# A change to a kernel

A Trainium2 kernel in Tile. Each change is traced through the code before it is run; then its result is given, and at the end why.

## The inputs

From the reference program:

~~~python
D_MODEL = 1024
BATCH = 1
SEQ = 512
DEPTH = 2
CHUNK = 64
Q_BLOCK = 128
N_MIXERS = 2
MEM_LEN = 256
MEM_WIDTH = D_MODEL // 4
MEM_HEADS = 4
MEM_HEAD_DIM = MEM_WIDTH // MEM_HEADS
TOKEN_WIDTH = D_MODEL - MEM_WIDTH
MIX_WIDTH = TOKEN_WIDTH + MEM_WIDTH
DIFF_HEAD_DIM = 64
DIFF_HEADS = TOKEN_WIDTH // (2 * DIFF_HEAD_DIM)
DIFF_PROJ = 3 * TOKEN_WIDTH + MEM_WIDTH
GLA_HEADS = 4
GLA_V_DIM = TOKEN_WIDTH // GLA_HEADS
GLA_K_DIM = GLA_V_DIM // 2
GLA_GATE_RANK = 16
GLA_GATE_TAU = 16.0
GLA_PROJ = 2 * GLA_HEADS * GLA_K_DIM + 2 * TOKEN_WIDTH + GLA_GATE_RANK + MEM_WIDTH
REL_BUCKETS = 32
REL_MAX_DIST = 128
D_FF = ((8 * D_MODEL // 3 + 127) // 128) * 128
CONV_WIDTH = 3
EPS = 1e-6
N_DIFF_LAYERS = (DEPTH + N_MIXERS - 1) // N_MIXERS
N_GLA_LAYERS = DEPTH // N_MIXERS
kernel_name = 'hybrid_diffattn_gla_memxattn_convffn'
_drawn_inputs = setup_inputs
def setup_inputs(seed: int = 0) -> dict:
    key = jax.random.key(seed)
    ks = jax.random.split(key, 21)
    f32 = jnp.float32
    def nrm(k, shape, scale):
        return jax.random.normal(k, shape, f32) * scale
    def gain(k, shape):
        return 1.0 + 0.05 * jax.random.normal(k, shape, f32)
    return {
        'x': nrm(ks[0], (BATCH, SEQ, D_MODEL), 1.0),
        'mem': nrm(ks[1], (BATCH, MEM_LEN, D_MODEL), 1.0),
        'rel_bias': nrm(ks[2], (REL_BUCKETS, DIFF_HEADS), 0.5),
        'attn_norm': gain(ks[3], (DEPTH, D_MODEL)),
        'ffn_norm': gain(ks[4], (DEPTH, D_MODEL)),
        'mem_norm': gain(ks[5], (DEPTH, D_MODEL)),
        'w_in_diff': nrm(ks[6], (N_DIFF_LAYERS, D_MODEL, DIFF_PROJ), D_MODEL ** -0.5),
        'diff_qk_norm': gain(ks[7], (N_DIFF_LAYERS, 2, DIFF_HEAD_DIM)),
        'diff_lambda': nrm(ks[8], (N_DIFF_LAYERS, 4, DIFF_HEAD_DIM), 0.1),
        'diff_out_norm': gain(ks[9], (N_DIFF_LAYERS, 2 * DIFF_HEAD_DIM)),
        'w_in_gla': nrm(ks[10], (N_GLA_LAYERS, D_MODEL, GLA_PROJ), D_MODEL ** -0.5),
        'gla_gate_w': nrm(ks[11], (N_GLA_LAYERS, GLA_GATE_RANK, GLA_HEADS * GLA_K_DIM), GLA_GATE_RANK ** -0.5),
        'gla_gate_b': nrm(ks[12], (N_GLA_LAYERS, GLA_HEADS * GLA_K_DIM), 0.1),
        'gla_out_norm': gain(ks[13], (N_GLA_LAYERS, GLA_V_DIM)),
        'w_mem_kv': nrm(ks[14], (DEPTH, D_MODEL, 2 * MEM_WIDTH), D_MODEL ** -0.5),
        'mem_qk_norm': gain(ks[15], (DEPTH, 2, MEM_HEAD_DIM)),
        'w_out': nrm(ks[16], (DEPTH, MIX_WIDTH, D_MODEL), MIX_WIDTH ** -0.5),
        'w_up': nrm(ks[17], (DEPTH, D_MODEL, 2 * D_FF), D_MODEL ** -0.5),
        'conv_w': nrm(ks[18], (DEPTH, CONV_WIDTH, 2 * D_FF), CONV_WIDTH ** -0.5),
        'conv_b': nrm(ks[19], (DEPTH, 2 * D_FF), 0.02),
        'w_down': nrm(ks[20], (DEPTH, D_FF, D_MODEL), D_FF ** -0.5),
    }
def setup_inputs(seed=0):
    import zlib
    import numpy as np
    out = dict(_drawn_inputs(seed))
    spreads = {}
    factors = {'mem_norm': 8.0,
     'gla_gate_b': 3.493,
     'gla_out_norm': 12.316,
     'mem_qk_norm': 8.0,
     'conv_b': 2.956}
    for name, (base, spread) in spreads.items():
        noise = np.random.default_rng([zlib.crc32(name.encode()), seed]).standard_normal(out[name].shape)
        drawn = base * np.exp(spread * noise) if base else spread * noise
        out[name] = __import__('jax').numpy.asarray(drawn.astype(out[name].dtype))
    for name, factor in factors.items():
        out[name] = (out[name] * factor).astype(out[name].dtype)
    return out
~~~

## The kernel

This version passes the check below. Parts that the changes do not touch are left out, as marked.

~~~python
import math
from bisect import bisect
from collections import deque
from contextlib import ExitStack
from itertools import cycle
import concourse.bass as bass
import concourse.tile as tile
from concourse import mybir
from concourse._compat import with_exitstack
F32 = mybir.dt.float32
F32R = mybir.dt.float32r
I32 = mybir.dt.int32
AF = mybir.ActivationFunctionType
ALU = mybir.AluOpType
AX = mybir.AxisListType
PSUM = bass.MemoryType.PSUM
DRAM = bass.MemoryType.DRAM
D = 1024
S = 512
KT = D // 128
NB = S // 128
MEM = 256
DFF = 2816
NJ = 2 * DFF // 128
EPS = 1e-6
LAM_INIT = 0.8 - 0.6 * math.exp(-0.3 * 0)
WTILE = 1024
HALVES = (6, 5)
XS = 36
WB = 6
STEPS, FILL = (8, 16), (4.65, 1.95, 1.8)
TOGETHER = (((0, 2), (0, 0)), ((0, 3),), ((0, 1), (1, 1)), ((1, 2), (1, 0)), ((1, 3),))
NT = 3 * len(TOGETHER)
PREPARE, FINISH = {4: 2, 6: 3, 9: 4, 11: 5}, {6: 0, 8: 1, 11: 2, 13: 3, 16: 4}
MLOGITS, MVALUES = {2: 0, 3: 1, 5: 2, 6: 3}, {5: 0, 8: 1}
K8 = tuple(range(KT))
C4 = tuple(range(4))
PASS = ([[(c, (0, 1, 6, 7, 2)) for c in C4], [(c, (3, 4, 5)) for c in C4]],
        [[(c, (0, 1, 2, 6, 7)) for c in (0, 1, 2)] + [(3, (0, 1, 2))],
         [(c, (3, 4, 5)) for c in (0, 1, 2)] + [(3, (6, 7, 3, 4, 5))]])
def _pieces():
    plan = []
    def piece(key, name, i, ks, *ranges):
        plan.append((key, name, i, ks, ranges))
    for l in range(2):
        if l == 0:
            w = "w_in_diff"
            piece(("qk", 0), w, 0, K8, (0, 256), (768, 1024))
            piece(("vm", 0), w, 0, K8, (1536, 1792), (2304, 2560))
            piece(("kv", 0), "w_mem_kv", 0, K8, (0, 512))
            piece(("qk", 1), w, 0, K8, (256, 512), (1024, 1280))
            piece(("v", 1), w, 0, K8, (1792, 2304))
            piece(("qk", 2), w, 0, K8, (512, 768), (1280, 1536))
            piece(("kv", 1), "w_mem_kv", 1, K8, (0, 512))
        else:
            w = "w_in_gla"
            piece(("gm", 1), w, 0, K8, (2304, 2576))
            for c in range(5):
                piece(("g", c), w, 0, K8, (512 * c, min(512 * c + 512, 2304)))
        for i, part in enumerate(PASS[l]):
            for c, ks in part:
                piece(("o", l, i, c), "w_out", l, ks, (256 * c, 256 * c + 256))
        base = 0
        for nq in HALVES:
            for q in range(base, base + nq):
                piece(("ua", l, q), "w_up", l, K8, (256 * q, 256 * q + 256))
                piece(("ug", l, q), "w_up", l, K8, (DFF + 256 * q, DFF + 256 * q + 256))
            for c in range(4):
                piece(("dn", l, base, c), "w_down", l, tuple(range(2 * base, 2 * base + 2 * nq)),
                      (256 * c, 256 * c + 256))
            base += nq
    return plan
def _blocks():
    out = []
    for key, name, i, ks, ranges in _pieces():
        w = sum(b - a for a, b in ranges)
        step = WTILE // w
        out.append([(name, i, ks[j:j + step], ranges, w) for j in range(0, len(ks), step)])
    return out
class Filler:
    def __init__(self):
        self.q = deque()
        self.credit = 0.0
    def add(self, cost, fn):
        self.q.append((cost, fn))
    def mark(self, name):
        self.q.append((0.0, name))
    def _pop(self):
        cost, fn = self.q.popleft()
        if isinstance(fn, str):
            return fn
        fn()
        self.credit -= cost
        return None
    def fill(self, us):
        self.credit = min(self.credit, 0.0) + us
        while self.q and (self.credit > 0 or isinstance(self.q[0][1], str)):
            self._pop()
    def need(self, name):
        if any(fn == name for _, fn in self.q):
            credit = self.credit
            while self._pop() != name:
                pass
            self.credit = credit
    def flush(self):
        while self.q:
            self._pop()
        self.credit = 0.0
@with_exitstack
def trunk(ctx, tc, head_d, x_t, mem_t, wpack, cols_a_d, cols_d, conv_d, gate_d, rel_bias, diff_lambda, consts, onehot, out):
    nc = tc.nc
    mm = nc.tensor.matmul
    V, A, G = nc.vector, nc.scalar, nc.gpsimd
    perm = ctx.enter_context(tc.tile_pool(name="perm", bufs=1))
    xs = ctx.enter_context(tc.tile_pool(name="xs", bufs=1))
    wp = ctx.enter_context(tc.tile_pool(name="wp", bufs=2))
    cp = ctx.enter_context(tc.tile_pool(name="cp", bufs=4))
    ps = ctx.enter_context(tc.tile_pool(name="ps", bufs=2, space=PSUM))
    dr = ctx.enter_context(tc.tile_pool(name="dr", bufs=1, space=DRAM))
    ctx.enter_context(tc.manual_schedule(engines={mybir.EngineType.PE}))
    def bank(tag):
        return ps.tile([128, 512], F32, name=f"ps_{tag}", tag=tag)
    def xtile():
        return xs.tile([128, S], F32, name="xt", tag="xs", bufs=XS)
    def split_tiles(pool=None, tag="xs", bufs=XS):
        pool = pool or xs
        return (pool.tile([128, S], F32R, name=tag + "h", tag=tag, bufs=bufs),
                pool.tile([128, S], F32R, name=tag + "l", tag=tag, bufs=bufs))
    def small(name, bufs=None):
        return cp.tile([128, 16], F32, name=name, tag=name, bufs=bufs)
    def blk(b, w=128):
        return slice(w * b, w * b + w)
    C = perm.tile([128, 512], F32, name="C")
    ident = C[:, 0:128]
    MP, MF = C[:, 128:256].bitcast(I32), C[:, 256:384].bitcast(I32)
    ones = C[:, 384:512]
    eps = perm.tile([128, 1], F32, name="eps")
    V.memset(eps, EPS)
    def transpose(dst, src):
        n = src.shape[0]
        nc.tensor.transpose(dst, src, ident[:n, :n])
    fed = {}
    def in_turn(ins, *behind):
        key = "A" if ins.ins.engine == mybir.EngineType.Activation else "V"
        if fed:
            for prev in (fed.get(key),) + behind:
                if prev is not None:
                    tc.add_manual_dep(ins.ins, prev.ins.name, mybir.DependencyInfo(
                        mybir.DependencyClass.NoSync, mybir.DependencyReason.DATA), reason="in turn")
            fed[key] = ins
        return ins
    def tables(name):
        tc.keep_in_program_order(A.preload_act_table_set(name))
    def newton(v, y, t):
        in_turn(V.tensor_mul(t, y, y))
        V.scalar_tensor_tensor(t, t, -0.5, v, op0=ALU.mult, op1=ALU.mult)
        V.scalar_tensor_tensor(y, t, 1.5, y, op0=ALU.add, op1=ALU.mult)
# ... lines 158 to 174 left out
    at = [0]
    def split_weights(c, raw, hi, lo, pin=()):
        ins = A.copy(hi[:, c], raw[:, c]), V.tensor_sub(lo[:, c], raw[:, c], hi[:, c].bitcast(F32))
        if fed:
            in_turn(ins[0], fed.get("exp"))
            in_turn(ins[1], fed.get("sum"))
        else:
            for i in pin:
                tc.keep_in_program_order(ins[i])
    def raw_tile():
        return wp.tile([128, WTILE], F32, name="raw", tag="raw", bufs=3)
    def load_raw(raw, n):
        nc.sync.dma_start(raw[:, :n], wpack[at[0], :, :n])
        at[0] += 1
        return raw
# ... lines 190 to 192 left out
    def ahead():
        while len(raw_q) < 3 and done[0] + len(raw_q) < len(order):
            _, n, w = order[done[0] + len(raw_q)]
            raw_q.append(load_raw(raw_tile(), n * w))
    def make_block(raws=None, pin=()):
# ... lines 198 to 206 left out
        hi, lo = (wp.tile([128, WTILE], F32R, name=t, tag=t, bufs=WB) for t in ("whi", "wlo"))
# ... lines 208 to 211 left out
    used = [0]
    def weights(key, by_block=False):
        i = used[0]
        assert plan[i][0] == key, (plan[i][0], key)
        limit = first_of[i] + WB if by_block else first_of[min(i + 2, len(plan))]
        while done[0] < min(max(limit, first_of[i + 1]), len(order)):
            make_block()
        used[0] += 1
        parts, made[i] = made[i], None
        return parts
    def freed(i, k):
        if k in [sum(len(b[2]) for b in blocks[i][:j + 1]) - 1 for j in range(len(blocks[i]))] and done[0] < len(order):
            make_block(pin=(0, 1))
    def split(hi, lo, src, gain, turn=False):
        ins = (A.activation(hi, src, AF.Copy, scale=gain),
               V.scalar_tensor_tensor(lo, src, gain, hi.bitcast(F32), op0=ALU.mult, op1=ALU.subtract))
        if turn:
            in_turn(ins[0])
            in_turn(ins[1])
    F = Filler()
    def gemm(sh, sl, nb, key, w, evac, hook=None):
        got, open_ = [], {}
        piece = [q[0] for q in plan].index(key)
        def unit(b, k0, k1):
            if not got:
                got.extend(weights(key, True))
            if k0 == 0:
                open_[b] = bank("mm")[:, :w]
            p = open_[b]
            for k in range(k0, k1):
                hi, lo = got[k]
                mm(p, sh[k][:, blk(b)], hi, start=k == 0, stop=False)
                mm(p, sh[k][:, blk(b)], lo, start=False, stop=False)
                mm(p, sl[k][:, blk(b)], hi, start=False, stop=k == KT - 1)
                if b == nb - 1:
                    freed(piece, k)
            if k1 == KT:
                if hook is not None and b == 0:
                    hook()
                evac(b, open_.pop(b))
        for b in range(nb):
            for k in range(0, KT, 2):
                F.add(6 * w / 2370.0, lambda b=b, k=k: unit(b, k, k + 2))
    def product(p, parts, n, pairs, ids=None):
        ids = range(len(parts)) if ids is None else ids
        first, last = (ids[0], ids[-1]) if len(ids) == len(parts) else (0, len(parts) - 1)
        for i in ids:
            (hi, lo), (bh, bl) = parts[i], pairs[i]
            mm(p, hi[:, blk(n)], bh, start=i == first, stop=False)
            mm(p, hi[:, blk(n)], bl, start=False, stop=False)
            mm(p, lo[:, blk(n)], bh, start=False, stop=i == last)
    xT = [None] * KT
    xh, xl = [None] * KT, [None] * KT
    xres = dr.tile([KT, 128, S], F32, name="xres")
    bias_d = dr.tile([6, 640], F32, name="bias_d")
    cols_a = perm.tile([128, 32], F32, name="cols_a")
    cols = perm.tile([128, 26], F32, name="cols")
    cv = [perm.tile([128, 4, NJ], F32, name=f"cv{l}") for l in range(2)]
    nlam = perm.tile([128, 1], F32, name="nlam")
    kmT = [None, perm.tile([128, 2, MEM], F32, name="kmT1")]
    vm = [None, perm.tile([128, 2, MEM], F32, name="vm1")]
    r_x = perm.tile([128, 3, 4], F32, name="r_x")
    r_mem = perm.tile([128, 2], F32, name="r_mem")
    def col(i, t=cols):
        return t[:, i:i + 1]
# ... lines 277 to 284 left out
    def group_norm(pool, y, nb, ng, d, on_dve=False):
        ss = small("ss")
        for b in range(0, nb, 2):
            sq = xtile()[:, :2 * ng * d]
            A.activation(sq, y[:, b:b + 2].rearrange("p b n -> p (b n)"), AF.Square)
            V.reduce_sum(ss[:, b * ng:(b + 2) * ng], sq.rearrange("p (g d) -> p g d", d=d), axis=AX.X)
        r = rsqrt(ss[:, :nb * ng], nb * ng, 1.0 / d, on_dve)
        yv = y.rearrange("p b (g d) -> p (b g) d", d=d)
        V.tensor_mul(yv, yv, r.unsqueeze(2).to_broadcast([128, nb * ng, d]))
    def bias_rows(rb, oh, bs):
        for c in (slice(0, 512), slice(512, 640)):
            n = c.stop - c.start
            p = bank("lg")
            mm(p[:6, :n], rb, oh[:, c], start=True, stop=True)
            V.tensor_copy(bs[c.start // 512], p[:6, :n])
    def lam(lv, lp):
        l2 = small("l2", 1)[:, :2]
        lv4 = lv.rearrange("p (a c b) -> p a c b", a=2, c=2)
        V.tensor_mul(lp, lv4[:, :, 0], lv4[:, :, 1])
        V.reduce_sum(l2, lp, axis=AX.X)
        A.activation(l2, l2, AF.Exp)
        V.scalar_tensor_tensor(nlam, l2[:, 1:2], -LAM_INIT, l2[:, 0:1], op0=ALU.add, op1=ALU.subtract)
    tables("natural_log_exp_and_others")
    memT = [xtile() for _ in range(4)]
    first = [bank("mm"), bank("mm"), bank("sm"), bank("sm")]
    def squares(src, acc):
        sq = xtile()
        A.activation(sq, src, AF.Square)
        if acc[0] is not None:
            V.tensor_add(sq, sq, acc[0])
        acc[0] = sq
    def token_rsqrt(tag, sq, nb, y, on_dve=False):
        p = bank(tag)
        for b in range(nb):
            mm(p[:, b:b + 1], sq[:, blk(b)], ones[:, 0:1], start=True, stop=True)
        return rsqrt(p[:, :nb], nb, 1.0 / D, on_dve, y=y)
    def small_vectors():
        for c in (c_dq, c_mq(0), c_mq(1)):
            V.tensor_scalar_mul(c, c, 0.125)
        V.tensor_scalar_mul(c_do, c_do, 1.0 - LAM_INIT)
        for t in range(3):
            V.tensor_scalar_mul(c_go(t), c_go(t), 0.5)
        lam(lv, xtile()[:, 0:128].rearrange("p (a b) -> p a b", a=2))
    E = mybir.EngineType
    load = nc.sync.dma_start
    with tc.tile_pool(name="ini", bufs=1) as ip, tc.manual_schedule(engines={E.Activation, E.DVE, E.Pool, E.SP}):
        idle = ip.tile([128, 512], F32, name="idle")
        rb = ip.tile([32, 6], F32, name="rb")
        oh = ip.tile([32, 640], F32, name="oh")
# ... lines 334 to 339 left out
        raws = [ip.tile([128, WTILE], F32, name=f"raw{i}") for i in range(4)]
        for t in (blk(0, S // 2), blk(1, S // 2)):
            A.dma_start(raws[0][:, t], wpack[0, :, t])
        head = ip.tile([128, 32 + S], F32, name="head")
# ... lines 344 to 351 left out
        at[0] = 4
# ... lines 353 to 358 left out
        parts, acc, split_w = [], [None], [None]
        made.append(parts)
        done[0] = 4
        def operands(k):
            if k % 2 == 0:
                split_w[0] = [wp.tile([128, WTILE], F32R, name=n, tag=n, bufs=WB) for n in ("whi", "wlo")]
            c = blk(k % 2, S)
            hi, lo = split_w[0]
            xh[k], xl[k] = split_tiles()
            if k == 0:
                for t in (blk(0, S // 2), blk(1, S // 2)):
                    V.tensor_copy(hi[:, t], raws[0][:, t])
                V.tensor_sub(lo[:, c], raws[0][:, c], hi[:, c].bitcast(F32))
                for t in (blk(0, S // 2), blk(1, S // 2)):
                    split(xh[0][:, t], xl[0][:, t], xT[0][:, t], col(0, head))
            else:
                split(xh[k], xl[k], xT[k], col(k, head))
                split_weights(c, raws[k // 2], hi, lo)
            parts.append((hi[:, c], lo[:, c]))
            squares(xT[k], acc)
        operands(0)
        for k in range(KT):
# ... lines 381 to 386 left out
            if k == KT - 2:
                for j in range(4):
                    if j == 3:
                        token_rsqrt("lg", acc[0], NB, r_x[:, 0])
                    make_block(second)
                weights(("qk", 0), True)
                small_vectors()
                for c in range(2):
                    load(bias_d[:, 512 * c:min(512 * c + 512, 640)], bs[c])
            hi, lo = parts[k]
            terms = (xh[k], hi), (xh[k], lo), (xl[k], hi)
            full, left, right = slice(0, S), blk(0, S // 2), blk(1, S // 2)
            todo = [(b, i, full) for b in range(NB) for i in range(3)]
            if k == 0:
                todo = [(0, 0, left), (1, 0, left), (0, 0, right), (1, 0, right)] + sorted(
                    [u for u in todo if u[:2] not in ((0, 0), (1, 0))], key=lambda u: u[1])
            for b, i, t in todo:
                xp, w = terms[i]
                mm(first[b][:, t], xp[:, blk(b)], w[:, t], start=k == 0 and i == 0 and t is not right,
                   stop=k == KT - 1 and i == 2)
    load(C[:, 0:384], consts[:, 0:384])
    for i in range(4):
        load(memT[i], mem_t[i])
    for l in range(2):
        load(cv[l].rearrange("p a b -> p (a b)"), conv_d[l])
    mem_acc = [None]
    def mem_squares():
        for i in range(4):
            squares(memT[i], mem_acc)
        sq = mem_acc[0]
        V.tensor_add(sq[:, 0:256], sq[:, 0:256], sq[:, 256:512])
    def mem_kv(l):
        hs, ls = [None] * KT, [None] * KT
        km = [None]
        def operands(ks=range(KT)):
            if l == 0:
                mem_squares()
            if km[0] is None:
                km[0] = xtile().rearrange("p (b n) -> p b n", b=2)
            for k in ks:
                if k % 2 == 0:
                    mh, ml = split_tiles()
                c = blk(k % 2, 256)
                hs[k], ls[k] = mh[:, c], ml[:, c]
                split(hs[k], ls[k], memT[k // 2][:, c], c_mem(l, k))
        def ev(b, p):
            in_turn(A.activation(km[0][:, b], p[:, :256], AF.Copy, scale=r_mem[:, b:b + 1]))
            in_turn(A.activation(vm[l][:, b], p[:, 256:], AF.Copy, scale=r_mem[:, b:b + 1]))
        def keys(tag="lg"):
            F.need(f"kv{l}")
            p = bank(tag)
            for hp in range(2):
                for b in range(2):
                    transpose(p[:, 256 * hp + 128 * b:256 * hp + 128 * b + 128], km[0][:, b, blk(hp)])
            in_turn(A.activation(kmT[l].rearrange("p a b -> p (a b)"), p, AF.Copy, scale=c_mk(l)))
        gemm(hs, ls, 2, ("kv", l), 512, ev,
             (lambda: token_rsqrt("lg", mem_acc[0], 2, r_mem)) if l == 0 else None)
        F.add(0.0, lambda: group_norm(None, km[0], 2, 4, 64))
        F.mark(f"kv{l}")
        return operands, keys
    class MemAttn:
        def __init__(self, pool, l, qm, mix, on_dve):
            self.pool, self.l, self.qm, self.mix, self.on_dve = pool, l, qm, mix, on_dve
            self.live = {}
        def norm(self):
            group_norm(self.pool, self.qm, NB, 4, 64, self.on_dve)
        def queries(self):
            self.qT = [xtile() for _ in range(2)]
            for hp in range(2):
                p = bank("tp")
                for b in range(NB):
                    transpose(p[:, blk(b)], self.qm[:, b, blk(hp)])
                in_turn(A.activation(self.qT[hp], p, AF.Copy, scale=c_mq(self.l)))
        def logits(self, *blocks):
            banks = [(bank(tag), bank(tag)) for _, tag in zip(blocks, ("lg", "sm"))]
            for b, pl in zip(blocks, banks):
                for hp in range(2):
                    for j in range(2):
                        hh = blk(j, 64)
                        mm(pl[j][:, blk(hp, 256)], self.qT[hp][hh, blk(b)], kmT[self.l][hh, hp], start=True, stop=True)
            for b, pl in zip(blocks, banks):
                self.softmax(b, pl)
        def softmax(self, b, pl):
            sm, rc = small("smm")[:, :4], small("rcm")[:, :4]
            for j in range(2):
                nm = small("nmm")
                in_turn(V.tensor_reduce(nm[:, :2], pl[j].rearrange("p (a b) -> p a b", a=2), axis=AX.X, op=ALU.max,
                                        negate=True))
                pe = xtile()
                for hp in range(2):
                    A.activation(pe[:, blk(hp, 256)], pl[j][:, blk(hp, 256)], AF.Exp, bias=nm[:, hp:hp + 1],
                                 accum_out=sm[:, 2 * j + hp:2 * j + hp + 1])
                V.reciprocal(rc[:, blk(j, 2)], sm[:, blk(j, 2)])
                pv = pe.rearrange("p (a b) -> p a b", a=2)
                V.tensor_mul(pv, pv, rc[:, blk(j, 2)].unsqueeze(2).to_broadcast([128, 2, 256]))
                self.live[2 * b + j] = pe
        def turn(self, u):
            pe = self.live[u]
            pt = bank("tp")
            for t in range(4):
                transpose(pt[:, blk(t)], pe[:, blk(t)])
            pT = xtile()
            in_turn((V.tensor_copy if self.l or u % 2 == 0 else A.copy)(pT, pt))
            self.live[u] = pT
        def values(self, pair):
            if pair == 0:
                for hp in range(2):
                    self.mix[6 + hp] = split_tiles() if self.l else split_tiles(self.pool, "mx", 4)
            po = bank("sm")
            for b in range(2):
                pT = [self.live.pop(2 * (2 * pair + b) + j) for j in range(2)]
                for hp in range(2):
                    for kb in range(2):
                        for j in range(2):
                            mm(po[blk(j, 64), blk(2 * hp + b)], vm[self.l][:, kb, blk(2 * hp + j, 64)],
                               pT[j][:, blk(2 * hp + kb)], start=kb == 0, stop=kb == 1)
            for hp in range(2):
                mh, ml = self.mix[6 + hp]
                split(mh[:, blk(pair, 256)], ml[:, blk(pair, 256)], po[:, blk(hp, 256)], 1.0, True)
    def diff_layer(pool, mix, acc):
        r = r_x[:, 0]
        qm = pool.tile([128, NB, MEM], F32, name="qm", bufs=1)
        kmT[0] = pool.tile([128, 2, MEM], F32, name="kmT0", bufs=1)
        vm[0] = pool.tile([128, 2, MEM], F32, name="vm0", bufs=1)
        v0 = pool.tile([128, NB, 256], F32, name="v0", bufs=1)
        v12 = pool.tile([128, NB, 512], F32, name="v12", bufs=1)
        vs = [v0, v12[:, :, 0:256], v12[:, :, 256:512]]
        qk = {}
        def halves(d0, d1):
            def ev(b, p):
                in_turn(A.activation(d0[:, b], p[:, :256], AF.Copy, scale=r[:, b:b + 1]))
                in_turn(A.activation(d1[:, b], p[:, 256:], AF.Copy, scale=r[:, b:b + 1]))
            return ev
        def project_qk(pr):
            qk[pr] = (pool.tile([128, NB, 256], F32, name="qs", bufs=1),
                      pool.tile([128, NB, 256], F32, name="ks", bufs=1))
            gemm(xh, xl, NB, ("qk", pr), 512, halves(*qk[pr]))
            F.mark(f"qk{pr}")
        heads, pairs, scales = {}, {}, []
        def norms(pr, i):
            F.need(f"qk{pr}")
            group_norm(pool, qk[pr][i], NB, 4, 64)
        def prepare(h):
            pr, j = divmod(h, 2)
            t2 = []
            for src, g, nm in zip(qk[pr], (c_dq, c_dk), ("qT", "kT")):
                dst = pool.tile([128, S], F32, name=nm, bufs=3)
                p = bank("tp")
                for b in range(NB):
                    transpose(p[:, blk(b)], src[:, b, blk(j)])
                in_turn(A.activation(dst, p, AF.Copy, scale=g))
                t2.append(dst)
            if j == 0:
                pairs[pr] = dict(s2=small("smd").rearrange("p (m b) -> p m b", b=8), nm=small("nmd"), rc=small("rcd"))
            heads[h] = dict(q=t2[0], k=t2[1], v=vs[pr], j=j, left=NB)
        live = {}
        def members(t):
            pr, s = divmod(t, len(TOGETHER))
            out, at = [], 0
            for j, i in TOGETHER[s]:
                out.append((2 * pr + j, i, 4 * j + i, at))
                at += 128 * (i + 1)
            return pr, out, at
        def bias(h):
            bt = heads[h]["bt"] = pool.tile([128, S], F32, name="bt", bufs=2)
            src = bass.AP(tensor=bias_d.tensor, offset=bias_d[h].offset + 1, ap=[[1, 128], [1, 512]])
            nc.sync.dma_start(bt, src)
            G.memset(bt[0:64, 0:64], -1e30)
        def logits(t):
            pr, group, _ = members(t)
            P = pairs[pr]
            s2, nm, rc = P["s2"], P["nm"], P["rc"]
            for h, _, _, _ in group:
                if "bt" not in heads[h]:
                    bias(h)
            pls = bank("lg"), bank("lg")
            for h, i, _, at in group:
                nk = 128 * (i + 1)
                cuts = (0, nk) if i == 0 else (0, nk // 2, nk)
                for k0, k1 in zip(cuts, cuts[1:]):
                    for m in range(2):
                        hh = blk(m, 64)
                        mm(pls[m][:, at + k0:at + k1], heads[h]["q"][hh, blk(i)], heads[h]["k"][hh, k0:k1],
                           start=True, stop=True)
            e = xtile(), xtile()
            for m in range(2):
                for h, i, g, at in group:
                    c = slice(at, at + 128 * (i + 1))
                    n1 = nm[:, 8 * m + g:8 * m + g + 1]
                    in_turn(V.tensor_tensor_reduce(
                        out=e[m][:, c], in0=pls[m][:, c], in1=heads[h]["bt"][:, 127 + 128 * i::-1], scale=-1.0,
                        scalar=1e38, op0=ALU.add, op1=ALU.min, accum_out=n1))
                    fed["exp"] = A.activation(e[m][:, c], e[m][:, c], AF.Exp, scale=-1.0, bias=n1,
                                              accum_out=s2[:, m, g:g + 1])
            ids = sorted(g for _, _, g, _ in group)
            step = max(ids[-1] - ids[0], 1)
            b, lr = slice(ids[0], ids[-1] + 1, step), slice(8 + ids[0], 9 + ids[-1], step)
            V.reciprocal(rc[:, b], s2[:, 1, b])
            V.scalar_tensor_tensor(rc[:, lr], rc[:, b], nlam, s2[:, 0, b], op0=ALU.mult, op1=ALU.mult)
            for _, i, g, at in group:
                c = slice(at, at + 128 * (i + 1))
                fed["sum"] = V.scalar_tensor_tensor(e[1][:, c], e[1][:, c], rc[:, 8 + g:9 + g], e[0][:, c],
                                                    op0=ALU.mult, op1=ALU.add)
            live[t] = e[1]
        def turn(t):
            _, _, n = members(t)
            pt = bank("tp")
            for c in range(0, n, 128):
                transpose(pt[:, c:c + 128], live[t][:, c:c + 128])
            wT = xtile()
            in_turn(A.copy(wT[:, :n], pt[:, :n]))
            live[t] = wT
        def values(t):
            pr, group, _ = members(t)
            wT = live.pop(t)
            for h, i, _, at in group:
                H = heads[h]
                if "po" not in H:
                    F.need(f"v{pr}")
                    H["po"] = bank("sm")
                for kb in range(i + 1):
                    mm(H["po"][:, blk(i)], wT[:, at + 128 * kb:at + 128 * kb + 128], H["v"][:, kb, blk(H["j"])],
                       start=kb == 0, stop=kb == i)
                H["left"] -= 1
                if H["left"] == 0:
                    output(h, pairs[pr]["s2"][:, 0, 4 * H["j"]:4 * H["j"] + NB])
        def output(h, s0):
            po = heads[h]["po"]
            rs, ss, sq = small("rs0")[:, :NB], small("ss")[:, :NB], xtile()
            V.reciprocal(rs, s0)
            for b in range(NB):
                in_turn(A.activation(sq[:, blk(b)], po[:, blk(b)], AF.Square, scale=rs[:, b:b + 1],
                                     accum_out=ss[:, b:b + 1]))
            y, close = rsqrt(ss, NB, 1.0 / 128, later=True)
            def scale():
                close()
                V.tensor_mul(rs, rs, y)
                o = heads[h]["o"] = pool.tile([128, NB, 128], F32, name="o", bufs=2)
                in_turn(V.tensor_mul(o, po.rearrange("p (b d) -> p b d", d=128),
                                     rs.unsqueeze(2).to_broadcast([128, NB, 128])))
            scales.append(scale)
        def finish(h):
            p = bank("tp")
            for b in range(NB):
                transpose(p[:, blk(b)], heads[h]["o"][:, b])
            mh, ml = split_tiles()
            split(mh, ml, p, c_do, True)
            mix[h] = (mh, ml)
        qk[0] = (pool.tile([128, NB, 256], F32, name="qs", bufs=1),
                 pool.tile([128, NB, 256], F32, name="ks", bufs=1))
        ev = halves(*qk[0])
        for b in range(NB):
            ev(b, first[b])
        norms(0, 0)
        norms(0, 1)
        gemm(xh, xl, NB, ("vm", 0), 512, halves(v0, qm))
        F.mark("v0")
        ops0, keys0 = mem_kv(0)
        F.fill(12.0)
        prepare(0)
        F.fill(2.5)
        prepare(1)
        ops0()
        F.fill(5.0)
        ma = MemAttn(pool, 0, qm, mix, False)
        fed["on"] = None
        for t in range(NT + 3):
            if t == 0:
                project_qk(1)
                gemm(xh, xl, NB, ("v", 1), 512, lambda b, p: in_turn(A.activation(
                    v12[:, b], p, AF.Copy, scale=r[:, b:b + 1])))
                F.mark("v1")
                project_qk(2)
            if t == 4:
                ops1, keys1 = mem_kv(1)
            if 4 <= t < 8:
                ops1((2 * t - 8, 2 * t - 7))
            if t == 2:
                keys0("tp")
            if t == 14:
                keys1("tp")
            if t == 10:
                load_x(x_t)
                out_proj(0, mix, 0, None)
            if t == 16:
                rest = out_proj(0, mix, 1, acc, 5)
            f = FILL[bisect(STEPS, t)]
            new = t == 5
            if t in PREPARE and t > 4:
                prepare(PREPARE[t])
            if t < NT and not new:
                logits(t)
            if t in FINISH:
                finish(FINISH[t])
            if 0 <= t - 2 < NT:
                values(t - 2)
            if t < NT and new:
                logits(t)
            F.fill(f)
            if 0 <= t - 1 < NT:
                turn(t - 1)
            while scales:
                scales.pop()()
            if t - 1 in MLOGITS:
                ma.turn(2 * MLOGITS[t - 1])
            if t in MVALUES:
                ma.values(MVALUES[t])
            if t in MLOGITS:
                ma.logits(MLOGITS[t])
            if t == NT + 2:
                F.flush()
            if t == 0:
                F.need("v0")
                ma.norm()
            F.fill(f / 2)
            if t == 4:
                prepare(PREPARE[t])
            if t in (3, 7):
                norms((t + 1) // 4, 0)
                norms((t + 1) // 4, 1)
            F.fill(f / 2)
            if t - 1 in MLOGITS:
                ma.turn(2 * MLOGITS[t - 1] + 1)
            if t == 1:
                ma.queries()
            if t == NT + 2:
                finish(5)
        fed.clear()
        rest()
        F.flush()
    def gla_layer(pool, mix, acc):
        r = r_x[:, 2]
        qm = pool.tile([128, NB, MEM], F32, name="qm", bufs=1)
        q = pool.tile([128, NB, 384], F32, name="q", bufs=1)
        k = pool.tile([128, NB, 384], F32, name="k", bufs=1)
        v = pool.tile([128, NB, 768], F32, name="gv", bufs=1)
        rr = pool.tile([128, NB, 768], F32, name="rr", bufs=1)
        gl = pool.tile([128, NB, 16], F32, name="gl", bufs=1)
        gl3, gw3 = split_tiles()
        gl3, gw3 = gl3[:96], gw3[:96, :384]
        rq, rh = small("rq", 2), small("rh", 1)
        def scales():
            token_rsqrt("sm", acc[0], NB, r_x[:, 2], True)
            V.tensor_scalar_mul(rq[:, :NB], r, 96.0 ** -0.5)
            V.tensor_scalar_mul(rh[:, :NB], r, 0.5)
        def copy(dst, src, b, sc=r):
            A.activation(dst, src, AF.Copy, scale=sc[:, b:b + 1])
        def ev_gl(b, p):
            copy(gl[:, b], p[:, :16], b)
            copy(qm[:, b], p[:, 16:], b)
        def ev_r(b, p, off, w):
            th = xtile()[:, :w]
            d = rr[:, b, off:off + w]
            A.activation(th, p, AF.Tanh, scale=rh[:, b:b + 1])
            copy(d, p, b)
            V.scalar_tensor_tensor(d, th, 1.0, d, op0=ALU.add, op1=ALU.mult)
        def ev0(b, p):
            copy(q[:, b], p[:, :384], b, rq)
            copy(k[:, b, :128], p[:, 384:], b)
        def ev1(b, p):
            copy(k[:, b, 128:], p[:, :256], b)
            copy(v[:, b, :256], p[:, 256:], b)
        gemm(xh, xl, NB, ("gm", 1), 272, ev_gl, scales)
        F.flush()
        gemm(xh, xl, NB, ("g", 0), 512, ev0)
        gemm(xh, xl, NB, ("g", 1), 512, ev1)
        F.mark("qk")
        gemm(xh, xl, NB, ("g", 2), 512, lambda b, p: copy(v[:, b, 256:], p, b))
        F.mark("v")
        gemm(xh, xl, NB, ("g", 3), 512, lambda b, p: ev_r(b, p, 0, 512))
        F.mark("r0")
        gemm(xh, xl, NB, ("g", 4), 256, lambda b, p: ev_r(b, p, 512, 256))
        F.mark("r1")
        ma = MemAttn(pool, 1, qm, mix, True)
        G.memset(gl3.bitcast(F32), 1.0)
        G.memset(gl3[32:64].bitcast(F32), 0.0)
# ... lines 763 to 767 left out
        V.tensor_sub(gw3[64:96], gw[64:96], gw3[64:96].bitcast(F32))
        F.fill(1.0)
        p = bank("tp")
        for b in range(NB):
            transpose(p[:16, blk(b)], gl[:, b])
# ... lines 773 to 781 left out
        for h in range(4):
# ... lines 783 to 789 left out
            sums.append(pool.tile([96, S], F32, name=f"gs{h}", bufs=1))
# ... lines 791 to 826 left out
        def products(h):
# ... lines 828 to 834 left out
            x = qx[h] = pool.tile([96, NB, 192], F32, name="qx", bufs=2)
# ... lines 836 to 842 left out
        def scores(h):
            pp = bank("lg")
            for b in range(NB):
                mm(pp[:, blk(b)], ke[:, blk(b)], qi[:, blk(b)], start=True, stop=True)
            V.copy_predicated(sv, MF.unsqueeze(1).to_broadcast([128, NB, 128]),
                              pp.rearrange("p (b n) -> p b n", b=NB))
        def past_scores(h, b2):
            pp = bank("lg")
            for b in (2 * b2, 2 * b2 + 1):
                mm(pp[:, blk(b % 2, 192)], ki[:, blk(b)], qx[h][:, b], start=True, stop=True)
            pv = pp[:, :384].rearrange("p (b c n) -> p b c n", b=2, c=3)
            V.copy_predicated(
                sv[:, 2 * b2:2 * b2 + 2].rearrange("p b (c n) -> p b c n", c=2),
                MP.rearrange("p (c n) -> p c n", c=2).unsqueeze(1).to_broadcast([128, 2, 2, 64]), pv[:, :, 0:3:2])
            A.copy(sv[0:64, 2 * b2:2 * b2 + 2, 64:128], pv[0:64, :, 1])
        def turn_keys(h):
            pt = bank("tp")
            for b in range(3):
                transpose(pt[:, blk(b, 96)], ed[:, blk(b)])
            kd[h] = pool.tile([128, 3, 96], F32, name="kd", bufs=1)
            A.copy(kd[h].rearrange("p b d -> p (b d)"), pt[:, :288])
        state = {}
        def states(h, b2):
# ... lines 866 to 871 left out
            for b in bs:
                sl = p[:96, blk(b % 2, 192)]
                sn = pool.tile([96, 192], F32, name="st", bufs=4)
# ... lines 875 to 879 left out
        def outputs(h, b2):
            hv = blk(h, 192)
            if b2 == 0:
                o_[h] = pool.tile([128, NB, 192], F32, name="go", bufs=2)
            po = bank("sm")
            for b in (2 * b2, 2 * b2 + 1):
                oc = blk(b % 2, 192)
                mm(po[:, oc], s[:, blk(b)], v[:, b, hv], start=True, stop=b == 0)
                if b:
                    mm(po[:, oc], qx[h][:, b, 0:128], state[b - 1], start=False, stop=True)
            A.copy(o_[h][:, 2 * b2:2 * b2 + 2].rearrange("p b d -> p (b d)"), po[:, :384])
        def gate(pair):
            F.need(f"r{pair}")
            for h in (2 * pair, 2 * pair + 1):
                V.tensor_mul(rr[:, :, blk(h, 192)], rr[:, :, blk(h, 192)], o_[h])
        def finish(pair):
            for t in range(3 * pair, 3 * pair + 3):
                p = bank("tp")
                for b in range(NB):
                    transpose(p[:, blk(b)], rr[:, b, blk(t)])
                mh, ml = split_tiles()
                split(mh, ml, p, c_go(t % 3))
                mix[t] = (mh, ml)
                F.fill(1.2)
        decays(0)
        F.need("qk")
        F.fill(2.5)
        products(0)
        F.fill(2.5)
        f = 3.6
        for h in range(4):
            scores(h)
            past_scores(h, 0)
            F.fill(f)
            past_scores(h, 1)
            turn_keys(h)
            if h < 3:
                decays(h + 1)
            F.fill(f)
            states(h, 0)
            states(h, 1)
            if h < 3:
                products(h + 1)
            F.fill(f)
            if h == 2:
                gate(0)
            outputs(h, 0)
            outputs(h, 1)
            group_norm(pool, o_[h], NB, 1, 192, True)
            F.fill(f)
            if h == 2:
                finish(0)
                load_x(xres)
                out_proj(1, mix, 0, None)
        gate(1)
        F.fill(5.6)
        finish(1)
        F.flush()
    def load_x(src):
        for k in range(KT):
            xT[k] = xtile()
            nc.sync.dma_start(xT[k], src[k])
    def update(n, p, gain, acc):
        in_turn(V.tensor_add(xT[n], xT[n], p))
        if gain is None:
            return
        xh[n], xl[n] = split_tiles()
        split(xh[n], xl[n], xT[n], gain(n))
        squares(xT[n], acc)
    def out_proj(l, mix, part, acc, late=None):
        got, kk = {}, dict(PASS[l][part])
        turns = cycle(("mm", "mm", "sm", "sm") if late is not None else ("mm", "sm") if acc else ("mm",))
        def unit(n, i):
            c, ks = n // 2, kk[n // 2]
            if i == 0:
                if c not in got:
                    got[c] = weights(("o", l, part, c))
                got["p", n] = bank(next(turns))
            p = got["p", n]
            product(p, got[c], n % 2, [mix[k] for k in ks], (i,))
            if i == len(ks) - 1:
                update(n, p, None if acc is None else (lambda k: c_ffn(l, k)), acc)
        def give(units):
            for u in units:
                F.add(0.65, lambda u=u: unit(*u))
        units = [(2 * c + n, i) for c, ks in PASS[l][part] for n in range(2) for i in range(len(ks))]
        if (l, part) == (0, 0):
            units[:10] = sorted(units[:10], key=lambda u: u[1] // 2)
        if late is None:
            return give(units)
        early = [u for u in units if u[0] < 4 and kk[u[0] // 2][u[1]] != late]
        give([u for u in early if u[0] < 3])
        return lambda: give([u for u in early if u[0] == 3] + [u for u in units if u not in early])
    def ffn(pool, l, acc):
        rB = pool.tile([128, S], F32, name="rB", bufs=1)
        us = [pool.tile([128, S + 128], F32, name=f"u{i}", bufs=1)[:, :S + 2] for i in range(4)]
        for u in us:
            G.memset(u[:, 0:2], 0.0)
        nu = [0]
        def up(parts, n):
            i = nu[0]
            nu[0] += 1
            p = bank("mm" if i % 4 < 2 else "sm")
            product(p, parts, n, list(zip(xh, xl)))
            return p, us[i % 4]
        def conv(p, u, j):
            V.tensor_mul(u[:, 2:], p, rB)
            c = pool.tile([128, S], F32, name="cvo", bufs=6)
            A.activation(c, u[:, 2:], AF.Identity, scale=cv[l][:, 2, j:j + 1], bias=cv[l][:, 3, j:j + 1])
            V.scalar_tensor_tensor(c, u[:, 1:S + 1], cv[l][:, 1, j:j + 1], c, op0=ALU.mult, op1=ALU.add)
            V.scalar_tensor_tensor(c, u[:, 0:S], cv[l][:, 0, j:j + 1], c, op0=ALU.mult, op1=ALU.add)
            return c
        def row_scales(sq):
            p = bank("tp")
            mm(p, ones, sq, start=True, stop=True)
            v, t = xtile(), xtile()
            A.activation(rB, p, AF.Ln, scale=1.0 / D, bias=eps)
            V.tensor_scalar(v, p, 1.0 / D, EPS, op0=ALU.mult, op1=ALU.add)
            A.activation(rB, rB, AF.Exp, scale=-0.5)
            newton(v, rB, t)
        base = 0
        for half, nq in enumerate(HALVES):
            mids = []
            for q in range(base, base + nq):
                wa = weights(("ua", l, q))
                wg = None
                for n in range(2):
                    ua = up(wa, n)
                    wg = wg or weights(("ug", l, q))
                    if q == 0 and n == 0:
                        row_scales(acc[0])
                    ug = up(wg, n)
                    ca = conv(*ua, 2 * q + n)
                    cg = conv(*ug, 22 + 2 * q + n)
                    A.activation(cg, cg, AF.Silu)
                    V.tensor_mul(ca, ca, cg)
                    mh, ml = split_tiles() if len(mids) < 5 else split_tiles(pool, "mid", 18)
                    A.copy(mh, ca)
                    V.tensor_sub(ml, ca, mh.bitcast(F32))
                    mids.append((mh, ml))
            last = half == 1
            if last and l == 0:
                tables("natural_log_exp_and_others")
            acc2 = [None]
            for c in range(4):
                pn = bank("lg"), bank("tp")
                parts = weights(("dn", l, base, c))
                for n in range(2):
                    product(pn[n], parts, n, mids)
                for n in range(2):
                    if last and l == 1 and c == 3 and n == 1:
                        for t, queue in ((blk(0, S // 2), nc.sync), (blk(1, S // 2), nc.scalar)):
                            V.tensor_add(xT[7][:, t], xT[7][:, t], pn[n][:, t])
# ... lines 1033 to 1041 left out
    acc = None
    for l in range(2):
        with tc.tile_pool(name=f"at{l}", bufs=2) as pool:
# ... lines 1045 to 1052 left out
        with tc.tile_pool(name=f"ff{l}", bufs=2) as pool:
# ... lines 1054 to 1057 left out
    same = (i[:, None] // 64) == (i[None, :] // 64)
# ... lines 1059 to 1070 left out
def kernel(**inputs):
# ... lines 1072 to 1079 left out
    def wide(a, n):
        return a.reshape(n, 128).T
    blocks = [b for piece in _blocks() for b in piece]
    wpack = np.zeros((len(blocks), 128, WTILE), np.float32)
    for i, (name, l, ks, ranges, w) in enumerate(blocks):
# ... lines 1085 to 1107 left out
    for name, a in layouts.items():
        a = np.ascontiguousarray(a)
        arrays[f"in_{name}_dram"] = a
        args.append(nc.dram_tensor(f"in_{name}_dram", a.shape, mybir.dt.from_np(a.dtype),
                                   kind="ExternalInput").ap())
    args.append(nc.dram_tensor("out_0_dram", (KT, 128, S), F32, kind="ExternalOutput").ap())
# ... lines 1114 to 1118 left out
~~~

## The check

Each version is built for the chip and then run in the instruction-level simulator with its race detector on. The run must end, and the outputs must be finite and agree with the reference within bounds. A version can fail by a data race, a semaphore race, a deadlock, NaN or inf, wrong values, a read of memory that it has not written, or a refusal by the build. The simulator fills memory that was never written with NaN and refuses most reads of bytes that still belong to an earlier tile. Tile gives a tile its slot at its first write; tiles of one tag take their slots in the order in which the code first writes them, while other ready work may be reordered; a deadlock over slots is found when the kernel is built.

## Change 1, to the kernel above

~~~diff
--- before.py
+++ after.py
@@ -28,14 +28,14 @@
 HALVES = (6, 5)
 XS = 36
 WB = 6
-STEPS, FILL = (8, 16), (4.65, 1.95, 1.8)
+STEPS, FILL = (8, 11, 16), (3.25, 3.4, 2.1, 2.2)
 TOGETHER = (((0, 2), (0, 0)), ((0, 3),), ((0, 1), (1, 1)), ((1, 2), (1, 0)), ((1, 3),))
 NT = 3 * len(TOGETHER)
-PREPARE, FINISH = {4: 2, 6: 3, 9: 4, 11: 5}, {6: 0, 8: 1, 11: 2, 13: 3, 16: 4}
-MLOGITS, MVALUES = {2: 0, 3: 1, 5: 2, 6: 3}, {5: 0, 8: 1}
+PREPARE, FINISH = {4: 2, 5: 3, 9: 4, 11: 5}, {6: 0, 8: 1, 11: 2, 13: 3, 16: 4}
+MLOGITS, MVALUES = {13: 0, 14: 1, 15: 2, 16: 3}, {16: 0}
 K8 = tuple(range(KT))
 C4 = tuple(range(4))
-PASS = ([[(c, (0, 1, 6, 7, 2)) for c in C4], [(c, (3, 4, 5)) for c in C4]],
+PASS = ([[(c, (0, 1, 2)) for c in C4], [(c, (3, 4, 6, 7, 5)) for c in C4]],
         [[(c, (0, 1, 2, 6, 7)) for c in (0, 1, 2)] + [(3, (0, 1, 2))],
          [(c, (3, 4, 5)) for c in (0, 1, 2)] + [(3, (6, 7, 3, 4, 5))]])
 def _pieces():
@@ -46,11 +46,11 @@
         if l == 0:
             w = "w_in_diff"
             piece(("qk", 0), w, 0, K8, (0, 256), (768, 1024))
-            piece(("vm", 0), w, 0, K8, (1536, 1792), (2304, 2560))
+            piece(("v", 0), w, 0, K8, (1536, 2048))
+            piece(("qk", 1), w, 0, K8, (256, 512), (1024, 1280))
             piece(("kv", 0), "w_mem_kv", 0, K8, (0, 512))
-            piece(("qk", 1), w, 0, K8, (256, 512), (1024, 1280))
-            piece(("v", 1), w, 0, K8, (1792, 2304))
             piece(("qk", 2), w, 0, K8, (512, 768), (1280, 1536))
+            piece(("vm", 2), w, 0, K8, (2048, 2560))
             piece(("kv", 1), "w_mem_kv", 1, K8, (0, 512))
         else:
             w = "w_in_gla"
@@ -419,9 +419,9 @@
         hs, ls = [None] * KT, [None] * KT
         km = [None]
         def operands(ks=range(KT)):
-            if l == 0:
-                mem_squares()
             if km[0] is None:
+                if l == 0:
+                    mem_squares()
                 km[0] = xtile().rearrange("p (b n) -> p b n", b=2)
             for k in ks:
                 if k % 2 == 0:
@@ -508,9 +508,9 @@
         qm = pool.tile([128, NB, MEM], F32, name="qm", bufs=1)
         kmT[0] = pool.tile([128, 2, MEM], F32, name="kmT0", bufs=1)
         vm[0] = pool.tile([128, 2, MEM], F32, name="vm0", bufs=1)
-        v0 = pool.tile([128, NB, 256], F32, name="v0", bufs=1)
-        v12 = pool.tile([128, NB, 512], F32, name="v12", bufs=1)
-        vs = [v0, v12[:, :, 0:256], v12[:, :, 256:512]]
+        v01 = pool.tile([128, NB, 512], F32, name="v01", bufs=1)
+        v2 = pool.tile([128, NB, 256], F32, name="v2", bufs=1)
+        vs = [v01[:, :, 0:256], v01[:, :, 256:512], v2]
         qk = {}
         def halves(d0, d1):
             def ev(b, p):
@@ -602,7 +602,7 @@
             for h, i, _, at in group:
                 H = heads[h]
                 if "po" not in H:
-                    F.need(f"v{pr}")
+                    F.need(f"v{pr // 2 * 2}")
                     H["po"] = bank("sm")
                 for kb in range(i + 1):
                     mm(H["po"][:, blk(i)], wT[:, at + 128 * kb:at + 128 * kb + 128], H["v"][:, kb, blk(H["j"])],
@@ -639,41 +639,39 @@
             ev(b, first[b])
         norms(0, 0)
         norms(0, 1)
-        gemm(xh, xl, NB, ("vm", 0), 512, halves(v0, qm))
+        gemm(xh, xl, NB, ("v", 0), 512, lambda b, p: A.activation(v01[:, b], p, AF.Copy, scale=r[:, b:b + 1]))
         F.mark("v0")
-        ops0, keys0 = mem_kv(0)
         F.fill(12.0)
         prepare(0)
         F.fill(2.5)
         prepare(1)
-        ops0()
-        F.fill(5.0)
+        F.flush()
         ma = MemAttn(pool, 0, qm, mix, False)
         fed["on"] = None
         for t in range(NT + 3):
             if t == 0:
                 project_qk(1)
-                gemm(xh, xl, NB, ("v", 1), 512, lambda b, p: in_turn(A.activation(
-                    v12[:, b], p, AF.Copy, scale=r[:, b:b + 1])))
-                F.mark("v1")
+                ops0, keys0 = mem_kv(0)
                 project_qk(2)
-            if t == 4:
+                gemm(xh, xl, NB, ("vm", 2), 512, halves(v2, qm))
+                F.mark("v2")
                 ops1, keys1 = mem_kv(1)
-            if 4 <= t < 8:
-                ops1((2 * t - 8, 2 * t - 7))
-            if t == 2:
+            if t < 4:
+                ops0((2 * t, 2 * t + 1))
+            if 8 <= t < 12:
+                ops1((2 * t - 16, 2 * t - 15))
+            if t == 12:
                 keys0("tp")
-            if t == 14:
-                keys1("tp")
-            if t == 10:
+            if t == 11:
                 load_x(x_t)
                 out_proj(0, mix, 0, None)
             if t == 16:
+                keys1("tp")
                 rest = out_proj(0, mix, 1, acc, 5)
             f = FILL[bisect(STEPS, t)]
             new = t == 5
-            if t in PREPARE and t > 4:
-                prepare(PREPARE[t])
+            if t == 11:
+                prepare(5)
             if t < NT and not new:
                 logits(t)
             if t in FINISH:
@@ -694,20 +692,23 @@
             if t in MLOGITS:
                 ma.logits(MLOGITS[t])
             if t == NT + 2:
-                F.flush()
-            if t == 0:
-                F.need("v0")
+                ma.turn(7)
+            if t == 11:
+                F.need("v2")
                 ma.norm()
             F.fill(f / 2)
-            if t == 4:
+            if t in (4, 5, 9):
                 prepare(PREPARE[t])
-            if t in (3, 7):
-                norms((t + 1) // 4, 0)
-                norms((t + 1) // 4, 1)
+            if t in (3, 8):
+                norms((t + 2) // 5, 0)
+                norms((t + 2) // 5, 1)
             F.fill(f / 2)
-            if t - 1 in MLOGITS:
+            if t == NT + 2:
+                ma.values(1)
+                F.flush()
+            elif t - 1 in MLOGITS:
                 ma.turn(2 * MLOGITS[t - 1] + 1)
-            if t == 1:
+            if t == 12:
                 ma.queries()
             if t == NT + 2:
                 finish(5)
@@ -963,8 +964,6 @@
             for u in units:
                 F.add(0.65, lambda u=u: unit(*u))
         units = [(2 * c + n, i) for c, ks in PASS[l][part] for n in range(2) for i in range(len(ks))]
-        if (l, part) == (0, 0):
-            units[:10] = sorted(units[:10], key=lambda u: u[1] // 2)
         if late is None:
             return give(units)
         early = [u for u in units if u[0] < 4 and kk[u[0] // 2][u[1]] != late]
~~~

### Trace

1. The diff, hunk by hunk:
 - Constants: `STEPS`/`FILL` become four levels, head 3 is prepared at t=5, memory attention moves to t=13..17, and `PASS[0]` moves k=6,7 to part 1.
 - `_pieces`: order is now qk0, v0, qk1, kv0, qk2, vm2, kv1.
 - `operands` in `mem_kv`: `mem_squares()` runs once, under `km[0] is None`.
 - `diff_layer`: `v01` and `v2` replace `v0` and `v12` in the same bytes, and `F.need` names v0 or v2.
 - Preamble: a plain gemm into `v01`, then `F.flush()`. Loop: the projections are queued at t=0 in the new order.
 - `prepare` for heads 2, 3 and 4 sits between the two `F.fill(f / 2)` calls. `norms` run at t=3 and t=8.
 - Tail: `ma.turn(7)`, then `ma.values(1)` and `F.flush()` at t=17. In `out_proj` the part-0 sort is gone.

2. Does the weight order match its use? The queue holds v0 first, then qk1, kv0, qk2, vm2, kv1, and later ("o",0,0,c). `_pieces` has the same order, so `assert plan[i][0] == key` holds. The piece ranges (1536, 2048) and (2048, 2560) cover V for pairs 0 and 1, then pair 2 with qm, which matches `halves(v2, qm)`.

3. Are the V names right? `pr // 2 * 2` gives 0, 0, 2. v0 is flushed before the loop. v2 is marked after vm2, and `F.need("v2")` at t=11 precedes `ma.norm()`. The indices (t+2)//5 give 1 at t=3 and 2 at t=8. This closes.

4. Are the memory operands ready before their gemm? `ops0` runs for t=0..3, two k each. kv0 follows 16 units of qk1, so it starts after about 20.7 us of fill, during t=3. `ops0((6,7))` at the top of t=3 precedes it, and the `mem_squares` guard makes one sum only. This closes.

5. The filler needs exact numbers. A 512-wide unit costs 6*512/2370 = 1.2962. `F.flush()` leaves `credit = 0.0`, and the queue is never empty in the span counted, so unit n is popped once cumulative fill exceeds (n-1)*1.2962. `need` restores credit, and no `need` pops anything up to t=5: at t=3 the qk1 mark is already gone (24.375 against 20.74). Unit numbers are qk1 1..16, kv0 17..24, qk2 25..40, vm2 41..56, kv1 57..64.

6. When does qk2 first write its tiles? `project_qk(2)` makes `qs` and `ks` with `bufs=1`, so `evac` of b=0 at unit 28 needs the slots that `qk[1]` holds. Unit 28 is popped above 27*1.2962 = 34.997. Each of t=0..4 gives 2*3.25, in all 32.5. The first `F.fill(f)` of t=5 brings 35.75. Unit 28 is therefore popped in that fill, before `turn(4)` and before `prepare(3)`.

7. Who still reads `qk[1]`? `prepare(3)` has pr=1, j=1 and transposes `qk[1]` from both tiles. It runs at t=5 after `F.fill(f)`, `turn(4)` and `F.fill(f / 2)`. So the evacuation of qk2 b=0 into the new `qs` waits for the q transposes of `prepare(3)`, and the one into the new `ks` waits for its k transposes. Can that resolve, since the second fill adds only unit 29, which takes the second "mm" bank? That bank alone does not block PE.

8. The "tp" banks have two slots. First writes come in this order: turn(3), prepare(2) q, prepare(2) k, turn(4), prepare(3) q, prepare(3) k. PE is under `manual_schedule`, so this order is fixed.
 - turn(4) takes one slot. Its exit is `in_turn(A.copy(wT[:, :n], pt[:, :n]))`.
 - `fed` is non-empty after `fed["on"] = None`, so `in_turn` adds a dependency on `fed["A"]`. That is the `d1` (`ks`) activation of qk2 b=0, issued in step 6.
 - prepare(3) q takes the other slot, and its evacuation is chained behind the turn(4) copy.
 - prepare(3) k needs a slot, and both are held.

9. The cycle:
 - the `ks` evacuation of qk2 b=0 waits for the old `ks` slot;
 - that slot waits for the k transposes of prepare(3);
 - those wait for a "tp" bank;
 - that bank waits for the copy of turn(4), or for the q evacuation behind it;
 - both are ordered behind the `ks` evacuation.
 
 Could the scheduler move the copy forward? The manual dependency forbids it. ACT and DVE have no other exit for these banks.

10. A cross-check against the kernel before the change. Its fills were 19.5 before the loop and 9.3 per trip. qk2 b=0 was unit 60, popped above 59*1.2962 = 76.5. `prepare(3)` stood at the top of t=6, at cumulative 75.3, before that write. The order there was reader first, and the count agrees with a passing version. The change reverses it.

11. Head 4's `prepare` at t=9 and head 5's at t=11 read `qk[2]`, which has no successor. They close.

12. The out-projection: part 0 needs mix[0..2], and mix[2] is finished at t=11. Part 1 reads mix[6].
 - `values(0)` at t=16 writes columns 0..255, and `values(1)` at t=17 comes after the first fill.
 - Cumulative fill at t=16 starts at 52 + 20.4 + 21 = 93.4. After t=16 it is 97.8, and after the first fill of t=17 it is 100.0.
 - The projections use 82.96 and part 0 uses 24*0.65 = 15.6. Units k=3 and k=4 of n=0 bring this to 99.86.
 - Credit of 0.14 remains, so unit k=6 is popped and multiplies all 512 columns of mix[6] before columns 256..511 are written.
 
 That would be a read of unwritten bytes, but only in a kernel that gets past scheduling.

13. `make_block` and `rsqrt` are left out in part or in whole, and nothing above rests on them. Two faults stand. The slot cycle at t=5 follows from fixed counts and enforced edges, and it is met while the kernel is being built. The early read of mix[6] would show only in simulation. The forecast is a deadlock over the `ks` slot and the "tp" banks.

Verdict before the run: it deadlocks (chance of passing: 5 in 100).

### Result

The version deadlocked.

~~~text
DeadlockException: Deadlock detected!
Tile bt_1624 (needed by I-1625, InstDMACopy from kernel.py::553) is waiting for a slot of tag 'bt' (without tag= or offset=, a tile's tag is its name) of pool 'at0' (bufs=2); all of that tag's slots are held by bt_1133, bt_1302.
Tile raw_1345 (needed by I-1346, InstDMACopy from kernel.py::187) is waiting for a slot of tag 'raw' (without tag= or offset=, a tile's tag is its name) of pool 'wp' (bufs=3); all of that tag's slots are held by raw_1044, raw_1056, raw_1081.
Tile ps_tp_1194 (needed by I-1195, InstMatmult from kernel.py::141) is waiting for a slot of tag 'tp' of pool 'ps' (bufs=2); all of that tag's slots are held by ps_tp_1172, ps_tp_1187.
Tile ks_626 (needed by I-1171, InstActivation from kernel.py::518) is waiting for a slot of tag 'ks' (without tag= or offset=, a tile's tag is its name) of pool 'at0' (bufs=1); all of that tag's slots are held by ks_624.
If the tiles on a line above must be live at the same time, raise bufs= for their tag or give some of them another tag.
  line 1113, in kernel: with _tile.TileContext(nc) as tc:
~~~

## Trying a fix

Steps 6 to 9 found this: `ks_626` is the `ks` of qk2 b=0 and waits for `ks_624`, held for `prepare(3)`; `ps_tp_1194` is a bank that `prepare(3)` transposes into, behind `ps_tp_1172` and `ps_tp_1187`. Step 12's early read of `mix[6]` is mended too.

~~~diff
--- before.py
+++ after.py
@@ -29,5 +29,5 @@
 XS = 36
 WB = 6
-STEPS, FILL = (8, 11, 16), (3.25, 3.4, 2.1, 2.2)
+STEPS, FILL = (8, 11, 16), (3.25, 3.4, 2.1, 1.5)
 TOGETHER = (((0, 2), (0, 0)), ((0, 3),), ((0, 1), (1, 1)), ((1, 2), (1, 0)), ((1, 3),))
 NT = 3 * len(TOGETHER)
@@ -671,6 +671,6 @@
             f = FILL[bisect(STEPS, t)]
             new = t == 5
-            if t == 11:
-                prepare(5)
+            if t in (5, 11):
+                prepare(PREPARE[t])
             if t < NT and not new:
                 logits(t)
@@ -698,5 +698,5 @@
                 ma.norm()
             F.fill(f / 2)
-            if t in (4, 5, 9):
+            if t in (4, 9):
                 prepare(PREPARE[t])
             if t in (3, 8):
~~~

At the top of t=5 the fill is 32.5, below 34.997, so `prepare(3)` reads `qk[1]` before unit 28 replaces it. With 1.5 the fill through t=17 is 93.4 + 6.0 = 99.4, below 99.86, so no unit of k=6 precedes `values(1)`. Heads 0 and 1 have left `logits` by then, so `qT` and `kT` have room. The remaining risk is the 36 `xs` slots around t=10, where a hand count gives about 35, and the left-out lines. Chance of passing: 77 in 100.

The patched version passed the check.

The pass confirms that the version builds and agrees with the reference with both edits together; it was not run on a chip. Taking `prepare(3)` before unit 28 cures the slot cycle. The `FILL` level of 1.5 was not tested alone. It gives up some filler work in trips 16 and 17, and leaves it to `F.flush()`. The place of `prepare(3)` rests on a count as well, 32.5 against 34.997. The order of `mix[6]` still rests on a count, 99.4 against 99.86; by the same count, queueing the k=3 and k=4 units first in `out_proj` would widen that margin.

## Why change 1 failed

A new tile in a `bufs=1` tag waits for every reader of the old one, so no reader may depend on something ordered behind the new tile's first write. Before the change the last reader stood ahead of that write by the filler's count alone.

Step 12's fault breaks another rule: a product may be queued only where it is popped after the writes of all the columns it reads. Before the change, `MVALUES` finished `mix[6]` at t=8.

On a chip. The build stops while the instructions are being ordered, so no program exists and nothing reaches a chip.

The trace in hindsight. The forecast of a deadlock was right, by the real cause. Steps 6 to 9 decided it, and the recount of step 10 holds too: in the kernel before the change the reader came first.

Step 12's second fault stands by the code. No run showed it, since the build stopped first and the patched version mends both places at once. The patched version keeps the k=6 unit in the queue until `ma.values(1)` has been issued.

To carry over. When a change moves a reader of a `bufs=1` tile or retimes a credit-driven filler, count the unit that first writes the successor against the last reader's place. Then follow the manual order edges through the PSUM banks that reader needs. Count the units that read late-written columns in the same way.
